# A change to a kernel

A Trainium2 kernel in raw Bass. Each change is traced through the code before it is run; then its result is given, and at the end why.

## The inputs

From the reference program:

~~~python
D_MODEL = 1024
BATCH = 1
SEQ = 256
DEPTH = 2
N_META = 16
EPS = 1e-6
MASK_VALUE = -1e30
SWA_HEADS = 8
SWA_KV_HEADS = 2
SWA_HEAD_DIM = 64
SWA_WINDOW = 128
SWA_BLOCK = 128
MLA_HEADS = 8
MLA_Q_LORA = 384
MLA_KV_LORA = 256
MLA_NOPE_DIM = 64
MLA_ROPE_DIM = 32
MLA_V_DIM = 64
MLA_QUERY_BLOCK = 128
ROPE_THETA = 10000.0
ATTN_ALIGN = 128
ATTN_SPLITS = (SWA_HEADS * SWA_HEAD_DIM, SWA_KV_HEADS * SWA_HEAD_DIM, SWA_KV_HEADS * SWA_HEAD_DIM,
               MLA_Q_LORA, MLA_KV_LORA, MLA_ROPE_DIM)
ATTN_IN = sum(ATTN_SPLITS)
ATTN_MIX = SWA_HEADS * SWA_HEAD_DIM + MLA_HEADS * MLA_V_DIM
GLA_HEADS = 4
GLA_KEY_DIM = D_MODEL // 2
GLA_VALUE_DIM = D_MODEL
GLA_HEAD_K = GLA_KEY_DIM // GLA_HEADS
GLA_HEAD_V = GLA_VALUE_DIM // GLA_HEADS
GLA_GATE_RANK = 16
GLA_GATE_TAU = 16.0
GLA_CHUNK = 64
GLA_SPLITS = (GLA_KEY_DIM, GLA_KEY_DIM, GLA_VALUE_DIM, GLA_VALUE_DIM, GLA_GATE_RANK)
GLA_IN = sum(GLA_SPLITS)
PEER_N_KEYS = 128
PEER_EXPERTS = PEER_N_KEYS ** 2
def setup_inputs(seed: int = 0) -> dict:
    key = jax.random.key(seed)
    ks = jax.random.split(key, 22)
    def nrm(i, shape, scale):
        return jax.random.normal(ks[i], shape, jnp.float32) * scale
    NA, NG = N_ATTN_LAYERS, N_GLA_LAYERS
    return {
        "x": nrm(0, (BATCH, SEQ, D_MODEL), 1.0),
        "meta_tokens": nrm(1, (N_META, D_MODEL), 1.0),
        "attn_norm": 1.0 + nrm(2, (NA, D_MODEL), 0.02),
        "attn_w_in": nrm(3, (NA, D_MODEL, ATTN_IN), D_MODEL ** -0.5),
        "mla_q_norm": 1.0 + nrm(4, (NA, MLA_Q_LORA), 0.02),
        "mla_w_uq": nrm(5, (NA, MLA_Q_LORA, MLA_HEADS * (MLA_NOPE_DIM + MLA_ROPE_DIM)), MLA_Q_LORA ** -0.5),
        "mla_kv_norm": 1.0 + nrm(6, (NA, MLA_KV_LORA), 0.02),
        "mla_w_ukv": nrm(7, (NA, MLA_KV_LORA, MLA_HEADS * (MLA_NOPE_DIM + MLA_V_DIM)), MLA_KV_LORA ** -0.5),
        "swa_sinks": nrm(8, (NA, SWA_HEADS), 0.5),
        "attn_w_out": nrm(9, (NA, ATTN_MIX, D_MODEL), ATTN_MIX ** -0.5),
        "gla_norm": 1.0 + nrm(10, (NG, D_MODEL), 0.02),
        "gla_w_in": nrm(11, (NG, D_MODEL, GLA_IN), D_MODEL ** -0.5),
        "gla_w_gate": nrm(12, (NG, GLA_GATE_RANK, GLA_KEY_DIM), GLA_GATE_RANK ** -0.5),
        "gla_b_gate": nrm(13, (NG, GLA_KEY_DIM), 0.1),
        "gla_out_norm": 1.0 + nrm(14, (NG, GLA_HEAD_V), 0.02),
        "gla_w_out": nrm(15, (NG, GLA_VALUE_DIM, D_MODEL), GLA_VALUE_DIM ** -0.5),
        "ffn_norm": 1.0 + nrm(16, (DEPTH, D_MODEL), 0.02),
        "peer_w_query": nrm(17, (DEPTH, D_MODEL, PEER_HEADS * PEER_KEY_DIM), D_MODEL ** -0.5),
        "peer_sub_keys": nrm(18, (DEPTH, 2, PEER_N_KEYS, PEER_KEY_DIM // 2), (PEER_KEY_DIM // 2) ** -0.5),
        "peer_u": nrm(19, (DEPTH, PEER_EXPERTS, D_MODEL), D_MODEL ** -0.5),
        "peer_v": nrm(20, (DEPTH, PEER_EXPERTS, D_MODEL), (PEER_HEADS * PEER_TOPK) ** -0.5),
        "final_norm": 1.0 + nrm(21, (D_MODEL,), 0.02),
    }
def setup_inputs(seed=0):
    import zlib
    import numpy as np
    out = dict(_drawn_inputs(seed))
    spreads = {}
    factors = {'attn_norm': 5.688,
     'mla_q_norm': 8.0,
     'mla_kv_norm': 8.0,
     'swa_sinks': 64.0,
     'gla_norm': 2.686,
     'gla_out_norm': 19.144,
     'ffn_norm': 31.117,
     'final_norm': 7.555}
    for name, (base, spread) in spreads.items():
        noise = np.random.default_rng([zlib.crc32(name.encode()), seed]).standard_normal(out[name].shape)
        drawn = base * np.exp(spread * noise) if base else spread * noise
        out[name] = __import__('jax').numpy.asarray(drawn.astype(out[name].dtype))
    for name, factor in factors.items():
        out[name] = (out[name] * factor).astype(out[name].dtype)
    return out
~~~

## The kernel

This version passes the check below. Parts that the changes do not touch are left out, as marked.

~~~python
import numpy as np
import concourse.bass as bass
from concourse import mybir
from contextlib import ExitStack
F32 = mybir.dt.float32
U32 = mybir.dt.uint32
ALU = mybir.AluOpType
ACT = mybir.ActivationFunctionType
AX = mybir.AxisListType.X
P = 128
D = 1024
KC = D // P
N_META, SEQ = 16, 256
NB = 3
ROWS = NB * P
PAD = ROWS - N_META - SEQ
LIVE = ROWS - PAD
EPS = 1e-6
NEG = -1e30
HEADS = 16
HALF = HEADS // 2
HD = 64
QD = 96
ROPE = 16
Q_LORA, KV_LORA = 384, 256
WINDOW = 128
GH, GK, GV = 4, 128, 256
GKD, GVD, RANK = GH * GK, GH * GV, 16
TAU = 16.0
# ... lines 30 to 36 stand in the diff
SHARE = (1, 5, 9)
GROUP = 2
GROUPS = TOPK // GROUP
GAIN_PART = 32
HEAD_GROUPS = ((0,), (1, 2, 3), (4, 5, 6, 7))
CONST_PARTS = [("ident", P), ("pick", P), ("place", P), ("iota", TOPK), ("tri", P), ("after", P),
               ("chunks", 2), ("neghalf", 8), ("cos", NB * ROPE), ("sin", NB * ROPE), ("mask_swa", 432), ("mask_mla", 432)]
CONST_AT = {}
_at = 0
for _n, _w in CONST_PARTS:
    CONST_AT[_n] = (_at, _w)
    _at += _w
CONST_COLS = _at
LIVE_CONSTS = CONST_AT["cos"][0]
SCORE_AT = {2: (0, 272), 0: (272, 16), 1: (288, 144)}
SCORES = 432
LIVE_AT = (0, N_META, N_META + P)
def constants():
    c = np.zeros((P, CONST_COLS), np.float32)
    def put(name, a):
        at, w = CONST_AT[name]
        c[:, at:at + w] = a.reshape(P, w)
    i = np.arange(P)
    put("ident", np.eye(P, dtype=np.float32))
    put("pick", (PAD + i[None] // PH == i[:, None]).astype(np.float32))
    put("place", (PAD + i[:, None] // PH == i[None]).astype(np.float32))
    put("iota", np.broadcast_to(np.arange(TOPK, dtype=np.float32), (P, TOPK)))
    same = i[:, None] // CHUNK == i[None] // CHUNK
    put("tri", (same & (i[:, None] <= i[None])).astype(np.float32))
    put("after", (same & (i[:, None] > i[None])).astype(np.float32))
    put("chunks", (i[:, None] // CHUNK == np.arange(2)[None]).astype(np.float32))
    put("neghalf", np.full((P, 8), -0.5, np.float32))
    inv = np.float32(10000.0) ** (-np.arange(0, 2 * ROPE, 2, dtype=np.float32) / np.float32(2 * ROPE))
    pos = np.stack([i + at for at in LIVE_AT], axis=1).astype(np.float32)
    ang = (pos[:, :, None] * inv[None, None]).astype(np.float32)
    put("cos", np.cos(ang))
    put("sin", np.sin(ang))
    for name, window in (("mask_swa", WINDOW), ("mask_mla", ROWS)):
        m = np.zeros((P, SCORES), np.float32)
        for b, (at, w) in SCORE_AT.items():
            q, k = (LIVE_AT[b] + i)[:, None], np.arange(w)[None]
            m[:, at:at + w] = np.where(((k <= q) & (q - k < window)) | ((b == 0) & (i[:, None] >= N_META)), 0.0, NEG)
        put(name, m)
    return c
class Steps:
    def __init__(self, eng, sem):
        self.eng, self.sem, self.n = eng, sem, 0
    def did(self, ins):
        ins.then_inc(self.sem, 1)
# ... lines 86 to 93 left out
def query_group(x):
    return next(n for n, heads in enumerate(HEAD_GROUPS) if x in heads)
def early_gla_units(b):
    return [("tr_gla", b, i) for i in range(2)] + [("g1T", b), ("la", b), ("after", b)]
def gla_units(full, rest):
    return (
        [("tr_gla", full, i) for i in range(2)] + [("g1T", full), ("gk", full)] + [("gk", b) for b in rest]
        + [("la", full), ("gq", full), ("gv", full, 0), ("after", full), ("cum", full), ("decay", full), ("tr_qd", full), ("tr_kd", full)]
        + [("gv", b, 0) for b in rest] + [("att", full), ("gv", full, 1)] + [("gv", b, 1) for b in rest] + [("gr", full, 0)]
        + [("st", b, i) for b in rest for i in range(2)] + [("u0", full, i) for i in range(2)]
        + [("o", full, i) for i in range(2)] + [("gr", full, 1)] + [("u1", full, i) for i in range(2)]
        + gain_units(3 if full == 1 else 5) + [("tr_go", full, i) for i in range(2)] + [("go", full, i) for i in range(2)]
        + [("tr_ffn1", full, i) for i in range(2)] + [("pq1", full, n) for n in range(len(HEAD_GROUPS))]
        + gain_units(4 if full == 1 else 6))
def gla_weights(full, rest):
    last = rest[-1] if rest else full
    return [(("gk", full), ("gk", last)), (("gq", full), ("gq", full)), (("gv0", full), ("gv", last, 0)),
            (("gv1", full), ("gv", last, 1)), (("gr0", full), ("gr", full, 0)), (("gr1", full), ("gr", full, 1)),
            (("gla_out0", full), ("go", full, 0)), (("gla_out1", full), ("go", full, 1)),
            (("wq1_0", full), ("pq1", full, 1)), (("wq1_1", full), ("pq1", full, 2))]
META_UNITS = [("tr_meta", 0), ("tr_meta", 1), ("pq_rows", 0), ("pq_rows", 1), ("pq_T",)]
def query_units(b):
    return [("tr_ffn0", b, i) for i in range(2)] + (gain_units(2) if b == 2 else []) + [("pq0", b, n) for n in range(len(HEAD_GROUPS))]
UNITS = (
    gain_units(0) + [("tr_attn", b, i) for b in range(NB) for i in range(2)] + [(n, b) for n in ("mid", "low", "qa") for b in range(NB)]
    + [(n, b, i) for n in ("tr_low", "uq", "ukv") for b in range(NB) for i in range(2)] + [("sk", 0), ("sk", 1)]
    + [("tr_o", 0, 0), ("tr_o", 0, 1), ("ao", 0, 0), ("ao", 0, 1)] + gain_units(1) + [("tr_o", b, i) for b in (1, 2) for i in range(2)]
    + META_UNITS + [("ao", 1, 0), ("ao", 1, 1)] + query_units(1)
    + [("ao", 2, 0), ("ao", 2, 1)] + query_units(2)
    + early_gla_units(0) + gla_units(1, [0]) + gla_units(2, []))
UNIT_AT = {u: n for n, u in enumerate(UNITS)}
assert len(UNIT_AT) == len(UNITS)
WEIGHTS = [("in_mid", ("mid", 2)), ("in_low", ("low", 2)), ("in_qa", ("qa", 2)), ("uq", ("uq", 2, 1)), ("ukv", ("ukv", 2, 1)),
           ("attn_out0", ("ao", 2, 0)), ("attn_out1", ("ao", 2, 1))]
WEIGHTS += gla_weights(1, [0]) + gla_weights(2, [])
GROUP_AT = {g: n for n, (g, _) in enumerate(WEIGHTS)}
UNIT_BANKS = (5, 6, 7)
def build(nc, io):
    ctx = ExitStack()
    with ctx:
        def sb(name, shape, dt=F32):
            return ctx.enter_context(nc.sbuf_tensor(name, shape, dt))
        def sem(name):
            return ctx.enter_context(nc.semaphore(name))
        h = sb("h", [P, NB, D])
        hn = sb("hn", [P, NB, D])
        hT = sb("hT", [P, KC, ROWS])
        gain = sb("gain", [P, D])
        qT = sb("qT", [P, 2, PH, P])
# ... lines 143 to 149 stand in the diff
        rows512 = sb("rows512", [48, 512])
        wgate, gain_rows = rows512[0:32, :], rows512[GAIN_PART:48, :]
        onorm = sb("onorm", [P, GV])
        def part(t, at, *shape):
            n = int(np.prod(shape))
            ap = t[:, at:at + n]
            if len(shape) == 1:
                return ap
            names = "abcd"[:len(shape)]
            return ap.rearrange(f"p ({' '.join(names)}) -> p {' '.join(names)}", **dict(zip(names, shape)))
        def const(name):
            at, w = CONST_AT[name]
            return con[:, at:at + w]
        ident = const("ident")
        bank = ctx.enter_context(nc.psum_tensor("bank", [P, 8 * 512], F32))
        def bk(n, a=0, b=512):
            return bank[:, n * 512 + a:n * 512 + b]
        at = 0
        def take(*shape):
            nonlocal at
            ap = part(arena, at, *shape)
            at += int(np.prod(shape))
            return ap
        v_all = take(NB, HEADS, HD)
        low = take(NB, Q_LORA + KV_LORA + 2 * ROPE)
        acon = take(CONST_COLS - LIVE_CONSTS)
        q_stage = take(2, NB, QD)
        k_stage = take(2, NB, QD)
        qT_head = take(2, LIVE)
        kT_head = take(2, LIVE)
        prob = take(2, SCORES)
        probT = take(2, NB * P)
        sink = take(HEADS)
# ... lines 183 to 189 stand in the diff
        q_all = part(gws, 0, NB, HEADS, QD)
        k_all = part(gws, NB * HEADS * QD, NB, HEADS, QD)
        q_swa, q_mla = q_all[:, :, 0:HALF, 0:HD], q_all[:, :, HALF:HEADS, :]
        k_mla = k_all[:, :, HALF:HEADS, :]
        masks = acon[:, 2 * NB * ROPE:]
        def acst(name):
# ... lines 196 to 202 stand in the diff
        pairs = sb("pairs", [P, 2 * TOPK * TOPK])
        cand = pairs[:, 0:256]
        cand_rest = pairs[:, 256:512]
        onehot = part(pairs, 0, 2 * TOPK, TOPK)
        rest = part(pairs, 256, 2, N_KEYS)
        best = sb("best", [P, TOPK])
        best_j = sb("best_j", [P, TOPK], U32)
        digit = sb("digit", [P, 2, TOPK], U32)
        digit_f = sb("digit_f", [P, 2, TOPK])
        picked = sb("picked", [P, 2, TOPK])
        idx = sb("idx", [P, 4, TOPK], U32)
        dots = sb("dots", [P, 2, TOPK])
        gl = sb("gl", [P, TOPK])
        gate_e = sb("gate_e", [P, 2, TOPK])
        z = sb("z", [P, 2, 4])
        wgt = sb("wgt", [P, 2, TOPK])
        xnow = bank[:, 0:1024]
        score = bk(2, 0, 256)
        yacc = bank[:, 1536:2560]
        gat = 0
        def gtake(*shape):
            nonlocal gat
            ap = part(gws, gat, *shape)
            gat += int(np.prod(shape))
            return ap
        gq = gtake(GKD)
        gk = gtake(2, GKD)
        gv = gtake(2, GVD)
        gr = gtake(GVD)
        la = gtake(2, GKD)
        ex = gtake(2, GKD)
        qdT = gtake(GKD)
        kdT = gtake(GKD)
        state0 = gtake(GH, GV)
        state1 = gtake(GH, GV)
        g1T = gtake(2, P)
        dec = gtake(2 * GH)
        gms = gtake(8)
        assert gat <= 10128, gat
        kd = la[:, 0, :]
        atm = la[:, 1, :]
        og = ex.rearrange("p s n -> p (s n)")
        sq = la.rearrange("p s n -> p (s n)")
        x_in = sem("x_in")
        con_in = sem("con_in")
        small_in = sem("small_in")
        rows_in = sem("rows_in")
        wq0_in = sem("wq0_in")
        w_in = [sem(f"w_in{i}") for i in range(WSLOTS)]
# ... lines 252 to 282 left out
        uv_in = [sem(f"uv_in{i}") for i in range(RING)]
# ... lines 284 to 313 left out
        KEY_BLOCKS = [(2, 1), (2, 2), (1, 1)]
# ... lines 315 to 333 left out
        EARLY = 4
        TENSOR_AT = ((7, 11, 12, 15), (1, 2, 5, 9), (2, 3, 8, 9, 12), (0, 4, 6, 10, 12), (2, 4, 10), (0, 3, 12), (0, 5, 9, 12))
        VECTOR_AT = ((5, 10), (8, 12), (4, 14), (12,), (3, 6, 10), (10, 12), ())
        SCALAR_AT = ((5,), (-1, 1, 4, 5), (-1, 3, 6), (2, 3), (-1, 0, 3), (-1,), (-1, 1, 4), (-1,))
        EARLY_TENSOR_AT = ((7, 11), (1, 9))
        EARLY_VECTOR_AT = ((5, 10), (8, 12))
        EARLY_SCALAR_AT = ((5,), (-1, 4), (-1,))
# ... lines 341 to 347 left out
        def by_tensor(g):
            return [k for k in range(TOPK) if k not in by_vector(g)]
        MIXED, ADDED = [0], [0]
        for g in range(TILES):
            MIXED.append(MIXED[-1] + len(by_tensor(g)))
            ADDED.append(ADDED[-1] + len(by_vector(g)))
        def wait_second_used(eng, g, k):
            if k in by_vector(g):
                eng.wait_ge(v_added, ADDED[g] + by_vector(g).index(k) + 1)
            else:
                eng.wait_ge(v_mixed, MIXED[g] + by_tensor(g).index(k) + 1)
        def rows_of(g, k, kind):
            return uvrow[:, (TOPK * g + k) % RING, kind * D:kind * D + D]
        def wait_landed(eng, g, k):
            n = TOPK * g + k
            eng.wait_ge(uv_in[n % RING], 16 * (n // RING + 1))
# ... lines 364 to 369 left out
        def _(sp):
            sp.dma_start(h[PAD:P, 0, :], io["meta_tokens"]).then_inc(x_in, 16)
            sp.dma_start(h[:, 1:3, :], io["x"].rearrange("a (b p) d -> p (a b) d", p=P)).then_inc(x_in, 16)
            sp.dma_start(ident, io["consts"][:, 0:P]).then_inc(rows_in, 16)
# ... lines 374 to 390 left out
            def load_group(n):
# ... lines 392 to 395 left out
                sp.dma_start(part(wring[:, n % WSLOTS, :], 0, kc, w),
# ... lines 397 to 423 left out
        def _(pool):
            n_root = [0]
            def root(ap_in, ap_out, w):
                n_root[0] += 1
                pool.wait_ge(norm_ms, n_root[0])
                nc.gpsimd.tensor_tensor(ap_out, ap_in, const("neghalf")[:, 0:w], ALU.pow).then_inc(norm_rs, 1)
# ... lines 430 to 445 left out
            def gather(g, k):
                n = TOPK * g + k
                if n >= RING:
                    wait_second_used(pool, (n - RING) // TOPK, (n - RING) % TOPK)
                nc.gpsimd.indirect_dma_start(
                    out=uvrow[:, n % RING, :], out_offset=None, in_=io["peer_uv"].rearrange("l e d -> (l e) d"),
                    in_offset=bass.IndirectOffsetOnAxis(ap=idx[:, g % 4, k:k + 1], axis=0)).then_inc(uv_in[n % RING], 16)
            def small_root(b):
                root(small[:, b:b + 1], small[:, 3 + b:4 + b], 1)
            for i in range(TILES):
                full, turn = mixer_turn(i)
                pool.wait_ge(idx_ready, i + 1)
                for k in range(TOPK):
# ... lines 459 to 469 left out
        def _(pe):
# ... lines 471 to 479 left out
            def transposes(u, sources, width=P, parts=P):
                b = begin(u)
                for i, src in enumerate(sources):
                    last = nc.tensor.transpose(bank[0:width, b * 512 + i * parts:b * 512 + (i + 1) * parts], src, ident[0:parts, 0:parts])
                end(last, u)
# ... lines 485 to 488 left out
            def project(u, w, lhs, n_k, width, parts=P):
                b = begin(u)
                for k in range(n_k):
                    last = nc.tensor.matmul(bank[0:parts, b * 512:b * 512 + width], lhs(k), w(k), start=(k == 0), stop=(k == n_k - 1))
                end(last, u)
# ... lines 494 to 503 left out
            def group_cols(w, width):
                v = part(w, 0, KC, width)
                return lambda k: v[:, k, :]
            def spread_gains(n):
                for i in range(2):
                    u = begin(("gain", n, i))
                    row = GAIN_PART + GAIN_ROW[n] + i
                    pick_row = ident[GAIN_PART:GAIN_PART + 10, row:row + 1].broadcast_to([10, P])
# ... lines 512 to 529 left out
            w = part(weights("uq"), 0, Q_LORA // P, HALF * QD)
# ... lines 531 to 536 left out
            def transpose_qk(hh, par):
# ... lines 538 to 541 left out
                for i, st in enumerate((q_stage, k_stage)):
                    for b in range(NB):
                        n, a = live_parts(b), i * 512 + LIVE_AT[b]
                        last = nc.tensor.transpose(bank[0:QD, a:a + n], st[0:n, par, b, :], ident[0:n, 0:n])
                last.then_inc(transposed, 1)
            def head_scores(hh, par):
# ... lines 548 to 551 left out
                for b in (2, 0, 1):
                    a, w = SCORE_AT[b]
                    last = nc.tensor.matmul(bk(2, a, a + w), qT_head[0:QD, par, LIVE_AT[b]:LIVE_AT[b] + P],
                                            kT_head[0:QD, par, 0:w], start=True, stop=True)
                last.then_inc(scored, 1)
            def transpose_probs(hh, par):
# ... lines 558 to 561 left out
                for at, (b, kb) in enumerate(KEY_BLOCKS):
                    a = SCORE_AT[b][0] + LIVE_AT[kb]
                    last = nc.tensor.transpose(bk(4, at * P, at * P + P), prob[:, par, a:a + P], ident)
                for b in range(NB):
                    a, q = SCORE_AT[b][0], live_parts(b)
                    last = nc.tensor.transpose(bank[0:N_META, 2560 + b * P:2560 + b * P + q], prob[0:q, par, a:a + N_META], ident[0:q, 0:q])
                last.then_inc(p_transposed, 1)
            def head_values(hh, windowed):
# ... lines 570 to 573 left out
                for b in range(NB):
                    keys = range(1, 3) if windowed and b == 2 else range(b + 1)
                    for kb in keys:
                        n = live_parts(kb)
                        at = KEY_BLOCKS.index((b, kb)) if kb else b
                        last = nc.tensor.matmul(bk(6, b * HD, b * HD + HD), probT[0:n, int(kb == 0), at * P:at * P + P],
                                                v_all[0:n, kb, hh, :], start=(kb == keys[0]), stop=(kb == b))
                last.then_inc(pv_done, 1)
            def keep_warm():
                nc.tensor.matmul(bk(3), ident, con[:, 0:512], start=True, stop=True)
# ... lines 584 to 596 left out
            w = part(weights("ukv"), 0, KV_LORA // P, D)
# ... lines 598 to 611 left out
            def meta_queries():
                wait_normed(pe, 1, 0)
                for half in range(2):
                    transposes(("tr_meta", half), [hn[:, 0, (4 * half + i) * P:(4 * half + i) * P + P] for i in range(4)])
                for i in range(2):
                    wait_emptied(pe, ("tr_meta", i))
                pe.wait_ge(wq0_in, 32)
                for i in range(2):
                    u = begin(("pq_rows", i))
                    for k in range(KC):
                        last = nc.tensor.matmul(bank[0:N_META, u * 512:u * 512 + 512], hT[:, k, PAD:P], wq0[:, i, k, :],
                                                start=(k == 0), stop=(k == KC - 1))
                    end(last, ("pq_rows", i))
                for i in range(2):
                    wait_emptied(pe, ("pq_rows", i))
                u = begin(("pq_T",))
                for x in range(PH):
                    last = nc.tensor.transpose(bk(u, x * N_META, x * N_META + N_META), q_rows[0:N_META, x * P:x * P + P],
                                               ident[0:N_META, 0:N_META])
                end(last, ("pq_T",))
                wait_emptied(pe, ("pq_T",))
                scores(0)
                for i in range(2):
                    last = nc.tensor.matmul(bk(i), const("pick"), hn[:, 0, 512 * i:512 * i + 512], start=True, stop=True)
                last.then_inc(x_ready, 1)
            def queries(layer, b, n):
                if n == 0:
                    for i in range(2):
                        wait_emptied(pe, (f"tr_ffn{layer}", b, i))
                u = begin((f"pq{layer}", b, n))
                for at, x in enumerate(HEAD_GROUPS[n]):
                    w = part(weights((f"wq1_{x // 4}", b)), 0, KC, 512) if layer else wq0[:, x // 4]
                    for k in range(KC):
                        last = nc.tensor.matmul(bk(u, at * P, at * P + P), w[:, k, (x % 4) * P:(x % 4) * P + P],
                                                hT[:, k, b * P:b * P + P], start=(k == 0), stop=(k == KC - 1))
                end(last, (f"pq{layer}", b, n))
            def scores(g):
                layer, b, x = GATHERED[g]
                if g:
                    wait_emptied(pe, (f"pq{layer}", b, query_group(x)))
                at_least(pe, scores_taken, g)
                nc.tensor.matmul(score, qT[:, b - 1, x, :] if g else q_meta[:, :], skT[:, layer, :], start=True, stop=True)\
                    .then_inc(scores_ready, 1)
            def mix(g, picks):
                layer, b, x = GATHERED[g]
                mine = by_tensor(g)
                for k in picks:
                    if k not in mine:
                        continue
                    first, last_one = x == 0 and k == mine[0], (x == PH - 1 or g == 0) and k == mine[-1]
                    if first:
                        at_least(pe, y_added, (g + PH - 1) // PH)
# ... lines 664 to 670 stand in the diff
                for i in range(2):
                    wait_emptied(pe, ("tr_gla", b, i))
                u = begin(("g1T", b))
                for k in range(KC):
                    last = nc.tensor.matmul(bank[0:RANK, u * 512:u * 512 + P], g1w[:, k, :], hT[:, k, b * P:b * P + P], start=(k == 0), stop=(k == KC - 1))
                end(last, ("g1T", b))
            def gate_logits(b, full):
                wait_emptied(pe, ("g1T", b))
                u = begin(("la", b))
                end(nc.tensor.matmul(bk(u), g1T[0:RANK + 1, place_of(b, full), :], wgate[0:RANK + 1, :], start=True, stop=True), ("la", b))
            def gates_after(b, full):
                pe.wait_ge(decay_ready, nth_gate(b))
                u = begin(("after", b))
                end(nc.tensor.matmul(bk(u), const("after"), la[:, place_of(b, full), :], start=True, stop=True), ("after", b))
            def early_gates(b, full):
                tr_stream("tr_gla", 2, b)
                yield
                gate_rows(b)
                yield
                gate_logits(b, full)
                yield
                gates_after(b, full)
                yield
            def mixer(full):
                rest = PASSES[full][:-1]
                def gproject(u, name, b):
                    project(u, group_cols(weights((name, full)), 512), rows_T(b), KC, 512)
                def states(u, i, place, c):
                    rs = slice(c * CHUNK, c * CHUNK + CHUNK)
                    ub = begin(u)
                    for x in (2 * i, 2 * i + 1):
                        last = nc.tensor.matmul(bk(ub, (x % 2) * GV, (x % 2) * GV + GV), gk[rs, place, x * GK:x * GK + GK],
                                                gv[rs, place, x * GV:x * GV + GV], start=True, stop=True)
                    end(last, u)
                tr_stream("tr_gla", 2 if full == 1 else 4, full)
                yield
                gate_rows(full)
                yield
                gproject(("gk", full), "gk", full)
                yield
                for b in rest:
                    gproject(("gk", b), "gk", b)
                yield
                gate_logits(full, full)
                yield
                gproject(("gq", full), "gq", full)
                yield
                gproject(("gv", full, 0), "gv0", full)
                yield
                gates_after(full, full)
                u = begin(("cum", full))
                end(nc.tensor.matmul(bk(u), const("tri"), la[:, 0, :], start=True, stop=True), ("cum", full))
                u = begin(("decay", full))
                for x in range(GH):
                    last = nc.tensor.matmul(bk(u, 2 * x, 2 * x + 2), la[:, 0, x * GK:x * GK + GK], const("chunks"), start=True, stop=True)
                end(last, ("decay", full))
# ... lines 727 to 737 left out
                for x in range(GH):
                    c = slice(x * GK, x * GK + GK)
                    last = nc.tensor.matmul(bk(u, x * GK, x * GK + GK), kdT[:, c], qdT[:, c], start=True, stop=True)
                end(last, ("att", full))
# ... lines 742 to 760 left out
                for i in range(2):
                    u = ("o", full, i)
                    ub = begin(u)
                    for x in (2 * i, 2 * i + 1):
# ... lines 765 to 767 left out
                        for c, st in enumerate((state0, state1)):
                            last = nc.tensor.matmul(bank[c * CHUNK:c * CHUNK + CHUNK, a:a + GV],
                                                    qdT[:, x * GK + c * CHUNK:x * GK + c * CHUNK + CHUNK],
                                                    st[:, x, :], start=False, stop=True)
                    end(last, u)
# ... lines 773 to 817 left out
            for i in range(TILES):
# ... lines 819 to 823 left out
                at = TENSOR_AT[turn] if full and turn < len(TENSOR_AT) else ()
                if 0 <= i - EARLY < len(EARLY_TENSOR_AT):
                    at = EARLY_TENSOR_AT[i - EARLY]
                scores_at = 4 if full and turn == 6 else 3
                for k in range(TOPK):
# ... lines 829 to 836 left out
                    if k in at:
# ... lines 838 to 841 left out
        def _(act):
            def copy_unit(u, dst, src=None, width=512, parts=P):
                b = unit_bank(u)
                wait_filled(act, u)
                is_emptied(nc.scalar.activation(dst, bank[0:parts, b * 512:b * 512 + width] if src is None else src(b),
                                                ACT.Copy), u)
# ... lines 848 to 865 left out
            for layer in range(2):
# ... lines 867 to 869 left out
                nc.scalar.activation(skT[0:64, layer, 0:P], bank[0:64, b * 512:b * 512 + P], ACT.Copy)
                is_emptied(nc.scalar.activation(skT[64:P, layer, P:2 * P], bank[64:P, b * 512:b * 512 + P], ACT.Copy), u)
            def take_qT(hh, par):
                act.wait_ge(transposed, hh + 3)
                nc.scalar.activation(qT_head[0:QD, par, :], bank[0:QD, 0:LIVE], ACT.Copy).then_inc(qT_ready, 1)
            def take_probT(hh):
                act.wait_ge(p_transposed, hh + 3)
                nc.scalar.activation(probT[:, 0], bk(4, 0, NB * P), ACT.Copy).then_inc(pt_low, 1)
            def exps(hh, par):
                act.wait_ge(nm_ready, hh + 1)
                act.sem_inc(go["act"], 1)
                nm = stat[:, par, 3:6]
                for b in range(NB):
                    a, w = SCORE_AT[b]
                    nc.scalar.activation(prob[:, par, a:a + w], prob[:, par, a:a + w], ACT.Exp, bias=nm[:, b:b + 1],
                                         accum_out=stat[:, par, 6 + b:7 + b])
                nc.scalar.activation(stat[:, par, 9:12], nm, ACT.Exp, bias=sink[:, bass.ds(hh, 1)]).then_inc(probs_ready, 1)
            def head_step(i, par, latent, live=range(-1, 3)):
                if 2 in live:
                    take_qT(i + 2, par)
                if 1 in live:
                    exps(i + 1, 1 - par)
                if 0 in live:
                    take_probT(i)
            head_step(-2, 0, 0, (2,))
            head_step(-1, 1, 0, (1, 2))
            pipeline(act, head_step)
            for b in range(NB):
                take_T("tr_o", b, tokens=live_parts(b))
                if b == 0:
                    take_gains(1)
            def meta_queries():
                for half in range(2):
                    copy_unit(("tr_meta", half), hT[:, 4 * half:4 * half + 4, 0:P], lambda u: bk(u).rearrange("p (c n) -> p c n", c=4))
                for i in range(2):
                    copy_unit(("pq_rows", i), q_rows[0:N_META, 512 * i:512 * i + 512], parts=N_META)
                copy_unit(("pq_T",), q_meta[:, :].rearrange("p (t h) -> p h t", h=PH), lambda u: bk(u, 0, P).rearrange("p (h t) -> p h t", h=PH))
            def take_rows(g):
                layer, b, _ = GATHERED[g]
                wait_normed(act, ((1, 1), (3, 5))[layer][b - 1], b)
                act.wait_ge(u_used, TOPK * g)
                nc.scalar.activation(xnow, hn[:, b, :], ACT.Copy).then_inc(x_ready, 1)
            def take_queries(layer, b, n):
                first, width = HEAD_GROUPS[n][0], len(HEAD_GROUPS[n]) * P
                copy_unit((f"pq{layer}", b, n), qT[:, b - 1, first:first + len(HEAD_GROUPS[n]), :].rearrange("p h n -> p (h n)"), width=width)
            def gate_exps(g):
                act.wait_ge(best_ready, g + 1)
                zs = z[:, g % 2, :]
                nc.scalar.activation(gate_e[:, g % 2, :], best[:, :], ACT.Exp, bias=zs[:, 0:1], accum_out=zs[:, 1:2]).then_inc(gate_exp, 1)
            def gelus(g, j):
                c = slice(GROUP * j, GROUP * j + GROUP)
                act.wait_ge(u_used, TOPK * g + GROUP * j + GROUP)
                nc.scalar.activation(gl[:, c], dots[:, g % 2, c], ACT.Gelu_apprx_tanh).then_inc(gelu_ready, 1)
            def diagonals(g, j):
                act.wait_ge(wgt_ready, GROUPS * g + j + 1)
# ... lines 925 to 934 stand in the diff
                is_emptied(nc.scalar.activation(dst, bk(unit_bank(u)), ACT.Copy, scale=scale), u)
            def take_gate_rows(b, full):
                copy_unit(("g1T", b), g1T[0:RANK, place_of(b, full), :], width=P, parts=RANK)
            def gate_logs(b, full):
                e = ex[:, place_of(b, full), :]
                act.wait_ge(minus_abs, nth_gate(b))
                nc.scalar.activation(e, e, ACT.Exp).then_inc(gate_exp1, 1)
                act.wait_ge(gate_exp1, nth_gate(b))
                nc.scalar.activation(e, e, ACT.Ln, bias=1.0).then_inc(gate_log, 1)
            def take_after(b, full):
                u = ("after", b)
                wait_filled(act, u)
                is_emptied(nc.scalar.activation(ex[:, place_of(b, full), :], bk(unit_bank(u)), ACT.Exp), u)
            def early_gates(b, full):
                take_T("tr_gla", b)
                yield
                take_gate_rows(b, full)
                yield
                gate_logs(b, full)
                yield
                take_after(b, full)
                yield
            def mixer(full):
                rest = PASSES[full][:-1]
                take_T("tr_gla", full)
                yield
                take_gate_rows(full, full)
                take_g(("gk", full), gk[:, 0, :])
                yield
                for b in rest:
                    take_g(("gk", b), gk[:, 1, :])
                yield
                gate_logs(full, full)
                take_g(("gq", full), gq, GK ** -0.5)
                yield
                take_g(("gv", full, 0), gv[:, 0, 0:512])
                yield
                take_after(full, full)
                u = ("cum", full)
                wait_filled(act, u)
                nc.scalar.activation(qdT, bk(unit_bank(u)), ACT.Exp)
                is_emptied(nc.scalar.activation(kdT, bk(unit_bank(u)), ACT.Exp, scale=-1.0), u)
                u = ("decay", full)
                wait_filled(act, u)
                is_emptied(nc.scalar.activation(dec, bk(unit_bank(u), 0, 2 * GH), ACT.Exp), u)
                yield
                take_g(("tr_qd", full), qdT)
                take_g(("tr_kd", full), kdT)
                for b in rest:
# ... lines 984 to 1023 left out
            for i in range(TILES):
# ... lines 1025 to 1029 left out
                at = SCALAR_AT[turn] if full else ()
                if 0 <= i - EARLY < len(EARLY_SCALAR_AT):
                    at = EARLY_SCALAR_AT[i - EARLY]
                if -1 in at:
                    next(pieces)
                for j in range(GROUPS):
                    gelus(i, j)
                    if j == GROUPS - 1 and i + 1 < TILES and (i == 0 or GATHERED[i + 1][2] == 0):
                        take_rows(i + 1)
                    diagonals(i, j)
                    if j in at:
# ... lines 1041 to 1049 left out
        def _(dve):
# ... lines 1051 to 1066 left out
            def norm_sums(blocks):
# ... lines 1068 to 1070 left out
                mean(small[:, blocks[0]:blocks[-1] + 1], D)
# ... lines 1072 to 1233 left out
            def choose_keys(g):
# ... lines 1235 to 1250 left out
                steps.chain(v.tensor_tensor(cand.rearrange("p (a b) -> p a b", a=TOPK),
                                            top[:, 0, :].unsqueeze(2).broadcast_to([P, TOPK, TOPK]),
                                            top[:, 1, :].unsqueeze(1).broadcast_to([P, TOPK, TOPK]), ALU.add))
# ... lines 1254 to 1260 left out
            def choose_experts(g):
                layer = GATHERED[g][0]
                steps.chain(v.tensor_copy(digit_f[:, :, :], digit[:, :, :]))
                steps.chain(v.tensor_tensor(onehot[:, :, :], digit_f[:, :, :].rearrange("p s k -> p (s k)").unsqueeze(2).broadcast_to([P, 2 * TOPK, TOPK]),
                                            const("iota").unsqueeze(1).broadcast_to([P, 2 * TOPK, TOPK]), ALU.is_equal))
                one = onehot[:, :, :].rearrange("p (s k) a -> p s k a", s=2)
                steps.chain(v.tensor_tensor(one, one, top_f[:, :, :].unsqueeze(2).broadcast_to([P, 2, TOPK, TOPK]), ALU.mult))
                steps.chain(v.tensor_reduce(out=picked[:, :, :].rearrange("p s k -> p (s k)"), in_=onehot[:, :, :], axis=AX, op=ALU.add))
                steps.chain(v.tensor_scalar(picked[:, 0, :], picked[:, 0, :], float(N_KEYS), float(layer * EXPERTS), ALU.mult, ALU.add))
                if g >= 4:
                    for k in (by_tensor(g - 4)[-1], *by_vector(g - 4)[-1:]):
# ... lines 1272 to 1285 left out
            def weigh(g, j):
# ... lines 1287 to 1293 left out
                c = slice(GROUP * j, GROUP * j + GROUP)
                dve.wait_ge(gelu_ready, GROUPS * g + j + 1)
                v.scalar_tensor_tensor(out=wgt[:, g % 2, c], in0=gate_e[:, g % 2, c], scalar=zs[:, 2:3], in1=gl[:, c],
                                       op0=ALU.mult, op1=ALU.mult).then_inc(wgt_ready, 1)
                for k in by_vector(g):
                    if k // GROUP == j:
                        dve.wait_ge(wgt_ready, GROUPS * g + j + 1)
                        add_second(g, k)
            def add_experts(g):
# ... lines 1303 to 1305 left out
                v.tensor_tensor(h[:, b, :], h[:, b, :], yacc, ALU.add).then_inc(y_added, 1)
                dve.wait_ge(y_added, (g + PH - 1) // PH + 1)
            def next_state(u, out, before, x, c):
                src = unit_ap(u)[:, (x % 2) * GV:(x % 2) * GV + GV]
                ins = v.scalar_tensor_tensor(out=out[:, x, :], in0=before[:, x, :], scalar=dec[:, 2 * x + c:2 * x + c + 1],
# ... lines 1311 to 1335 left out
            def mixer(full):
# ... lines 1337 to 1357 left out
                is_emptied(v.tensor_tensor(atm.rearrange("p (h n) -> p h n", h=GH), unit_ap(u).rearrange("p (h n) -> p h n", h=GH),
                                           const("tri").unsqueeze(1).broadcast_to([P, GH, P]), ALU.mult), u)
                yield
                wait_emptied(dve, ("att", full))
                for b in rest:
                    for i in range(2):
                        wait_emptied(dve, ("st", b, i))
                for x in range(GH):
                    next_state(("u0", full, x // 2), state1, state0, x, 0)
                wait_emptied(dve, ("u0", full, 1))
                dve.sem_inc(state1_ready, 1)
                yield
                wait_emptied(dve, ("o", full, 1))
                for x in range(GH):
                    c = slice(x * GV, x * GV + GV)
                    squares(og[:, c], sq[:, c], gms[:, x:x + 1])
                steps.settle()
                mean(gms[:, 0:4], GV)
                n_norm[0] += 1
                steps.settle()
                dve.sem_inc(norm_ms, 1)
                yield
                for x in range(GH):
                    next_state(("u1", full, x // 2), state0, state1, x, 1)
                wait_emptied(dve, ("u1", full, 1))
                yield
                dve.wait_ge(silu_tanh, full)
                steps.chain(v.scalar_tensor_tensor(out=gr, in0=sq, scalar=1.0, in1=gr, op0=ALU.add, op1=ALU.mult))
                dve.wait_ge(norm_rs, n_norm[0])
                for x in range(GH):
                    c = slice(x * GV, x * GV + GV)
                    steps.did(v.scalar_tensor_tensor(out=og[:, c], in0=og[:, c], scalar=gms[:, 4 + x:5 + x], in1=onorm[:, :],
                                                     op0=ALU.mult, op1=ALU.mult))
                steps.settle()
                v.tensor_tensor(og, og, gr, ALU.mult).then_inc(og_ready, 1)
                yield
                for i in range(2):
                    add_to_h(("go", full, i), full, i)
                for i in range(2):
                    wait_emptied(dve, ("go", full, i))
                norm_sums([full])
                yield
                norm_rows(3 if full == 1 else 5, [full])
                yield
            for i in range(2):
                add_to_h(("ao", 0, i), 0, i)
            for i in range(2):
                wait_emptied(dve, ("ao", 0, i))
            norm(1, [0])
            wait_emptied(dve, ("sk", 0))
            wait_emptied(dve, ("sk", 1))
            choose_keys(0)
            choose_sums(0)
# ... lines 1411 to 1424 stand in the diff
            pieces = iter(())
            for i in range(1, TILES):
                full, turn = mixer_turn(i)
                if full and turn == 0:
                    pieces = mixer(full)
                if i == EARLY:
                    pieces = early_gates(0, 1)
                at = VECTOR_AT[turn] if full and turn < len(VECTOR_AT) else ()
                if 0 <= i - EARLY < len(EARLY_VECTOR_AT):
                    at = EARLY_VECTOR_AT[i - EARLY]
                for k in range(TOPK):
                    dot(i, k)
                    if k == 0:
                        weigh(i - 1, GROUPS - 1)
                    if k == 1 and i + 1 < TILES:
                        choose_keys(i + 1)
                    if k == 4 and i + 1 < TILES:
                        choose_sums(i + 1)
                    if k == 7 and i + 1 < TILES:
                        choose_experts(i + 1)
                    if k == 3 and (i == 1 or GATHERED[i - 1][2] == PH - 1):
                        add_experts(i - 1)
                    if k in at:
                        next(pieces)
                    if k == 5 and i == 2:
                        mixed_attention(2)
                    if k == 10 and i == 2:
                        norm_rows(1, [2])
                    if k == 5 and i == 26:
                        norm_sums([1])
                    if k == 10 and i == 26:
                        norm_rows(6, [1])
                    if k and k % GROUP == 0:
                        weigh(i, k // GROUP - 1)
            weigh(TILES - 1, GROUPS - 1)
            add_experts(TILES - 1)
            norm(6, [2])
SMALL_LOADS = 10
_INS = ["x", "meta_tokens", "attn_norm", "attn_w_in", "mla_q_norm", "mla_w_uq", "mla_kv_norm", "mla_w_ukv", "swa_sinks",
        "attn_w_out", "gla_norm", "gla_w_in", "gla_w_gate", "gla_b_gate", "gla_out_norm", "gla_w_out", "ffn_norm",
        "peer_w_query", "peer_sub_keys", "final_norm"]
def kernel(**inputs):
    import concourse.bacc as bacc
    from concourse.bass_utils import run_bass_kernel_spmd
    nc = bacc.Bacc("TRN2", target_bir_lowering=False, num_devices=1)
    arrays = {n: np.ascontiguousarray(inputs[n]) for n in _INS}
    arrays["final_norm"] = arrays["final_norm"].reshape(1, D)
    arrays["consts"] = constants()
    arrays["peer_uv"] = np.concatenate([inputs["peer_u"], inputs["peer_v"]], axis=-1)
    io = {n: nc.dram_tensor(n, a.shape, mybir.dt.from_np(a.dtype), kind="ExternalInput").ap() for n, a in arrays.items()}
    io["out"] = nc.dram_tensor("out", (1, SEQ, D), F32, kind="ExternalOutput").ap()
# ... lines 1476 to 1478 left out
~~~

## The check

Each version is built for the chip and then run in the instruction-level simulator with its race detector on. The run must end, and the outputs must be finite and agree with the reference within bounds. A version can fail by a data race, a semaphore race, a deadlock, NaN or inf, wrong values, a read of memory that it has not written, or a refusal by the build. The simulator fills memory that was never written with NaN and refuses most reads of bytes that still belong to an earlier tile.

## Change 1, to the kernel above

~~~diff
--- before.py
+++ after.py
@@ -30,7 +30,8 @@
 CHUNK = 64
 TOPK, N_KEYS, PH = 16, 128, 8
 EXPERTS = N_KEYS * N_KEYS
-RING = 8
+RING = 9
+DIAGS = 8
 WSLOTS = 2
 GATHERED = [(0, 0, 0)] + [(layer, b, x) for layer in range(2) for b in (1, 2) for x in range(PH)]
 TILES = len(GATHERED)
@@ -143,7 +144,7 @@
         skT = sb("skT", [P, 2, 2 * N_KEYS])
         con = sb("con", [P, LIVE_CONSTS])
         wring = sb("wring", [P, WSLOTS, KC * 512])
-        arena = sb("arena", [P, RING * 2 * D + TOPK * P])
+        arena = sb("arena", [P, RING * 2 * D + DIAGS * P])
         gws = sb("gws", [P, 10128])
         small = sb("small", [P, 64])
         g1w = sb("g1w", [P, KC, RANK])
@@ -183,7 +184,7 @@
         low_gain = take(Q_LORA + KV_LORA)
         stat = take(2, 16)
         rt = take(4 * NB * HALF * ROPE)
-        assert at <= RING * 2 * D + TOPK * P, at
+        assert at <= RING * 2 * D + DIAGS * P, at
         wq0 = part(gws, 0, 2, KC, 512)
         q_rows = part(gws, 2 * KC * 512, D)
         q_meta = part(gws, 2 * KC * 512 + D, P)
@@ -196,7 +197,7 @@
             a, w = CONST_AT[name]
             return acon[:, a - LIVE_CONSTS:a - LIVE_CONSTS + w]
         uvrow = part(arena, 0, RING, 2 * D)
-        wdiag = part(arena, RING * 2 * D, TOPK, P)
+        wdiag = part(arena, RING * 2 * D, DIAGS, P)
         top = sb("top", [P, 2, TOPK])
         top_i = sb("top_i", [P, 2, TOPK], U32)
         top_f = sb("top_f", [P, 2, TOPK])
@@ -664,7 +665,7 @@
                     wait_landed(pe, g, k)
                     pe.wait_ge(diag_ready, MIXED[g] + mine.index(k) + 1)
                     for i in range(2):
-                        last = nc.tensor.matmul(yacc[:, 512 * i:512 * i + 512], wdiag[:, k, :],
+                        last = nc.tensor.matmul(yacc[:, 512 * i:512 * i + 512], wdiag[:, k % DIAGS, :],
                                                 rows_of(g, k, 1)[:, 512 * i:512 * i + 512], start=first, stop=last_one)
                     last.then_inc(v_mixed, 1)
             def gate_rows(b):
@@ -925,10 +926,10 @@
                 for k in by_tensor(g):
                     if k // GROUP != j:
                         continue
-                    before = [t for t in range(g) if k in by_tensor(t)][-1:]
+                    before = [n for n in range((TOPK * g + k) % DIAGS, TOPK * g + k, DIAGS) if n % TOPK in by_tensor(n // TOPK)][-1:]
                     if before:
-                        wait_second_used(act, before[0], k)
-                    nc.scalar.activation(wdiag[:, k, :], ident if g else const("place"), ACT.Copy,
+                        wait_second_used(act, before[0] // TOPK, before[0] % TOPK)
+                    nc.scalar.activation(wdiag[:, k % DIAGS, :], ident if g else const("place"), ACT.Copy,
                                          scale=wgt[:, g % 2, k:k + 1]).then_inc(diag_ready, 1)
             def take_g(u, dst, scale=1.0):
                 wait_filled(act, u)
@@ -1411,14 +1412,14 @@
             choose_experts(0)
             mixed_attention(1)
             norm_rows(1, [1])
-            for k in range(RING):
+            for k in range(TOPK // 2):
                 dot(0, k)
             choose_keys(1)
             choose_sums(1)
             choose_experts(1)
-            for j in range(RING // GROUP - 1):
+            for j in range(GROUPS // 2 - 1):
                 weigh(0, j)
-            for k in range(RING, TOPK):
+            for k in range(TOPK // 2, TOPK):
                 dot(0, k)
                 if k % GROUP == 0:
                     weigh(0, k // GROUP - 1)
~~~

### Trace

1. The hunks in order.
- Constants: `RING` 8 to 9 and new `DIAGS = 8`. These touch `uvrow` slots, the `uv_in` semaphore list and the gather wait distance.
- `arena`: 8·2048+16·128 = 18432 floats becomes 9·2048+8·128 = 19456.
- The `at` assert takes the new arena size.
- `wdiag`: 16 slots become 8, and its base moves from float 16384 to 18432.
- `mix` reads `wdiag[:, k % DIAGS, :]`.
- `diagonals` gets a new `before` list, a new wait and the slot `k % DIAGS`.
- Vector prologue for tile 0: `RING` is replaced by `TOPK // 2` and `GROUPS // 2`.

2. Space. The arena grows by 4096 bytes per partition, so the total is needed. `h`, `hn` and `hT` take 12288 each, 36864; `gain` 4096 gives 40960; `qT` 8192 gives 49152; `skT` 2048 gives 51200. `con` has 128+128+128+16+128+128+2+8 = 666 columns, 2664 bytes, giving 53864. `wring` 32768 gives 86632; `arena` 77824 gives 164456; `gws` 40512 gives 204968. `small` 256, `g1w` 512, `rows512` 2048 and `onorm` 1024 give 208808. The three `top` tiles add 384, 209192; `pairs` 2048, 211240; `best` and `best_j` 128, 211368; `digit`, `digit_f` and `picked` 384, 211752; `idx` 256, 212008; `dots` 128, `gl` 64, `gate_e` 128, `z` 32 and `wgt` 128 give 212488. The Trainium skill's SBUF page gives about 208 KiB usable on trn2 after the descriptor scratch, 212992 bytes. The margin is only a few hundred bytes; rounding `con` up to 32 bytes costs 24. The printed allocations fit. Whether an omitted line allocates another tile cannot be settled here.

3. Is the attention overlay of the arena disturbed? The `take` sizes are 3072+2016+960+576+576+544+544+864+768+16+640+32+1536 = 12144 floats, under 19456, so the assert holds. Slots 0 to 5 overlap these bytes as before, at the same addresses. Slot 8 is floats 16384 to 18431 and `wdiag` is 18432 to 19455, both above 12144. The early gather into slot 8 meets no attention data.

4. Ring trips. `n = TOPK * g + k`, slot `n % 9`. Trips n = 0 to 8 do not wait. Trip n = 9 uses slot 0 and waits for the second use of (0,0). Trip n = 100, which is (6,4), uses slot 1 and waits for n = 91, (5,11). The last, n = 527, which is (32,15), uses slot 5 and waits for 518, (32,6). `wait_landed` expects `16 * (n // RING + 1)`: 16 for n = 0, 32 for n = 9, 944 for n = 527. Slot 5 holds n = 5, 14, …, 527, which is 59 gathers, and 59·16 = 944. The counts agree.

5. Can two gathers on one `uv_in` semaphore be in flight together? The Trainium skill's DMA page warns that a shared semaphore can fill early. Gather n is issued only after `wait_second_used` for n−9. That use follows the weight, which follows the gelu that waits for `u_used`, hence the dot on the landed row. If k belongs to `by_vector`, `v_added` covers it. One gather per slot is in flight, so the count cannot be met early. The same chain puts the `u` and `v` reads before the overwrite.

6. Diagonal slots. `TOPK` is 16, so (16g+k) % 8 = k % 8, and writer and reader agree on the slot. The range starts at k % 8, steps by 8 and stops before 16g+k. For (0,3) it is empty. For (0,11) it holds n = 3. For (1,2) it holds 2 and 10. The filter keeps tensor entries and `[-1:]` takes the latest. If n−8 is a vector pick, no diagonal was written for it, and the wait falls on n−16 or earlier, the true last reader. `// TOPK` and `% TOPK` turn n back into (tile, k), and membership in `by_tensor` sends `wait_second_used` to `v_mixed`.

7. Does that wait protect the overwrite? `last.then_inc(v_mixed, 1)` sits on the second of two matmuls, and the TensorE page says matmuls complete in program order. `MIXED[g] + by_tensor(g).index(k) + 1` is reached only after both halves have read the diagonal. In the other direction, `diag_ready` with `MIXED[g] + mine.index(k) + 1` needs scalar and tensor picks in one order. `diagonals` walks `by_tensor(g)` by group, and `by_tensor` is ascending. The write-to-read order closes too.

8. Can the shorter diagonal buffer deadlock? The scalar queue used to be able to hold 16 diagonals; now diagonal n waits for the mix of n−8. Before the change, `gelus(g, j)` already waited for `u_used` through n, dot n needed gather n, and gather n needed the second use of n−8. So mix(n−8) already had to precede gelu(n), which the scalar queue issues ahead of diagonal n. The new edge mix(n−8) to diagonal n is weaker than that old path, and the tensor queue's order is unchanged. No cycle can come from it, for tile 0 as well: diagonal (0,8) waits on mix (0,0), which gather 8 formerly waited for.

9. Can the ninth row deadlock? Gather n now needs use n−9, where the in-order pool queue formerly needed it for gather n−1. That is a relaxation. `mix` at the first tensor pick of tiles 1, 9, 17 and 25 waits on `y_added`, raised by `add_experts(i - 1)` at k == 3; dot (g,3) needs use 16g−6, in the prior tile, so progress continues.

10. Did other buffers rely on the tighter ring? `gl` is single: `gelus(g, j)` overwrites what `weigh(g - 1, j)` read. The dots it waits for need use n−9, seven picks past the same group of tile g−1, so that read has finished. `wgt` is double by tile, and n−9 lies after tile g−2. `idx[:, g % 4]` is guarded by the waits on tile g−4 in `choose_experts`. None needed distance eight exactly.

11. Vector prologue. `TOPK // 2` = 8 and `GROUPS // 2 - 1` = 3, the old values 8 and 8/2−1. The dots run 0 to 7, then `weigh` 0 to 2, then dot 8 with `weigh(0, 3)`. With `RING` kept in those loops, dot 8 would have joined the first and the even-k weighing would have shifted; the literals avoid that.

12. Operands: the `wdiag` slice keeps its [128,128] F32 SBUF shape, legal as stationary operand and as activation output. One more semaphore is used; the total cannot be formed, and 256 exist.

13. Weighing. The riskiest new access is the diagonal slot rewritten after eight picks, closed by `wait_second_used(act, before[0] // TOPK, before[0] % TOPK)` on a count matching the last reader. The residual risk is the narrow space margin, if an omitted line allocates more. The forecast is a pass.

Verdict before the run: it passes the check (chance of passing: 90 in 100).

### Result

The version passed the check. It also gave the right result on a Trainium2 chip.

## Why change 1 passed

A near version deadlocked:

~~~text
DeadlockException: Deadlock detected!
simulate(): machine quiescent with 28 timeline(s) still parked — deadlock:
  core 0 I-292: parked on SemWait { wait: SyncWait { sync_type: semaphore, id: 152, ant_name: Some("v_mixed"), wait_mode: sem_ge_imm, wait_value: Some(7), wait_reg: None }, receive_overhead_ns: 8 }
  core 0 I-3278: parked on SemWait { wait: SyncWait { sync_type: semaphore, id: 168, ant_name: Some("diag_ready"), wait_mode: sem_ge_imm, wait_value: Some(7), wait_reg: None }, receive_overhead_ns: 29 }
[cut]
~~~

From that version to this one:

~~~diff
--- before.py
+++ after.py
@@ -1413,12 +1413,12 @@
             mixed_attention(1)
             norm_rows(1, [1])
-            for k in range(RING):
+            for k in range(TOPK // 2):
                 dot(0, k)
             choose_keys(1)
             choose_sums(1)
             choose_experts(1)
-            for j in range(RING // GROUP - 1):
+            for j in range(GROUPS // 2 - 1):
                 weigh(0, j)
-            for k in range(RING, TOPK):
+            for k in range(TOPK // 2, TOPK):
                 dot(0, k)
                 if k % GROUP == 0:
~~~

Raising `RING` to 9 could most easily have broken tile 0's vector prologue, whose loops had borrowed `RING` = 8 as half of `TOPK`. Here `range(GROUPS // 2 - 1)` gives `weigh(0, j)` for j = 0 to 2, and `range(TOPK // 2, TOPK)` starts at the even pick 8, so `weigh(0, k // GROUP - 1)` supplies j = 3.

The near version kept `RING` there. `range(RING // GROUP - 1)` still gave j = 0 to 2, but the last loop ran from 9, and its even picks 10, 12 and 14 gave j = 4, 5 and 6. `weigh(0, 3)` was never issued.

`diagonals(0, 3)` waits for `wgt_ready` at 4 while three increments exist. The next `weigh(0, 4)` waits for `gelu_ready` at 5, which the scalar queue can raise only after that blocked step. The code alone decides this.

The message fits: if picks 0 to 6 are all in `by_tensor(0)`, `diag_ready` at 7 is likely the mix of pick 6, in group 3, and `v_mixed` at 7 likely the gather of n = 15, which needs the use of pick 6. The scalar and vector waits are not in the printed part.

The diagonal ring holds separately: `before` finds the last tensor use of the same `k % DIAGS` slot.

The trace in hindsight. Step 11 decided it: its three `weigh` calls and then `weigh(0, 3)` at dot 8 are right. One clause there is false: "the even-k weighing would have shifted". With `RING` kept, picks 10, 12 and 14 still weigh groups 4, 5 and 6, as before; nothing shifts, but group 3 is dropped, and the run then deadlocks. The trace described the danger without following it to that hang, and ranked the diagonal slot as riskiest.

Step 2's sum of 212488 bytes recounts correctly but left omitted allocations open; step 12 left the semaphore total open. The passing build settles both doubts about fit. The simulator pass and the chip's right result both stand for this version; the near version was not run on a chip by anything printed.

To carry over. When a ring depth changes, check each loop that borrows that constant as a schedule split, and list every index its calls cover: an odd start can drop one call that a counted semaphore needs.
